# A change to a kernel

A Trainium2 kernel in raw Bass. Each change is traced through the code before it is run; then its result is given, and at the end why.

## The inputs

From the reference program:

~~~python
D_MODEL = 1024
BATCH = 1
SEQ = 512
DEPTH = 2
N_A_LAYERS = DEPTH // 2
N_B_LAYERS = DEPTH - N_A_LAYERS
SSM_EXPAND = 2
D_INNER = SSM_EXPAND * D_MODEL
SSM_HEAD_DIM = 64
SSM_HEADS = D_INNER // SSM_HEAD_DIM
SSM_GROUPS = 4
SSM_STATE = 128
CONV_WIDTH = 4
CHUNK = 256
CONV_DIM = D_INNER + 2 * SSM_GROUPS * SSM_STATE
SSM_IN_DIM = D_INNER + CONV_DIM + SSM_HEADS
MLA_HEADS = 16
QK_NOPE = 64
QK_ROPE = 32
V_HEAD = 64
Q_LORA = 384
KV_LORA = 256
ROPE_BASE = 10000.0
Q_BLOCK = 128
MLA_IN_DIM = Q_LORA + MLA_HEADS * V_HEAD
EPS = 1e-6
DEPTH_2 = 1
CHUNK_2 = 128
A_WIDTH = D_MODEL
A_HEADS = 8
A_HEAD_DIM = A_WIDTH // A_HEADS
B_WIDTH = D_MODEL
B_GROUPS = 16
B_GROUP_DIM = B_WIDTH // B_GROUPS
CONV_WIDTH_2 = 3
D_FF = ((8 * D_MODEL // 3 + 127) // 128) * 128
N_IN = 2 * A_WIDTH + 3 * B_WIDTH + 2 * D_MODEL
_drawn_inputs = setup_inputs
def setup_inputs(seed=0):
    out = dict(first_inputs(seed))
    for name, value in second_inputs(seed + 1).items():
        if name != "x":
            out[name + "_2"] = value
    return out
def setup_inputs(seed=0):
    import zlib
    import numpy as np
    out = dict(_drawn_inputs(seed))
    spreads = {}
    factors = {'g_pre': 3.906,
     'ssm_conv_b': 4.161,
     'ssm_g_out': 6.064,
     'kv_g_in': 8.0,
     'kv_g_latent': 8.0,
     'mla_g_q': 8.0,
     'g_final': 82.313,
     'sgu_norm_2': 100.375,
     'sgu_b_2': 92.041,
     'ffn2_norm_2': 20.116,
     'ssm_D': 2.926,
     'ffn1_norm_2': 8.0,
     'mix_norm_2': 3.879,
     'conv_w_2': 3.138,
     'w_proj_b_2': 3.172}
    for name, (base, spread) in spreads.items():
        noise = np.random.default_rng([zlib.crc32(name.encode()), seed]).standard_normal(out[name].shape)
        drawn = base * np.exp(spread * noise) if base else spread * noise
        out[name] = __import__('jax').numpy.asarray(drawn.astype(out[name].dtype))
    for name, factor in factors.items():
        out[name] = (out[name] * factor).astype(out[name].dtype)
    return out
~~~

## The kernel

This version passes the check below. Parts that the changes do not touch are left out, as marked.

~~~python
from collections import defaultdict
from contextlib import ExitStack
import numpy as np
import concourse.bass as bass
from concourse import mybir
F32 = mybir.dt.float32
F32R = mybir.dt.float32r
BF16 = mybir.dt.bfloat16
I32 = mybir.dt.int32
ACT = mybir.ActivationFunctionType
ALU = mybir.AluOpType
AX = mybir.AxisListType
D = 1024
S = 512
KT = D // 128
EPS = 1e-6
# ... lines 17 to 22 left out
SCALE = 96 ** -0.5
# ... lines 24 to 33 left out
def vec_columns():
    at, out = 0, {}
# ... lines 36 to 81 left out
def ssm_steps():
    steps, due, gates, no = [], [], [], 0
    def tile(n):
        nonlocal no
        no += 1
        now = [x for x in due if x[0] <= no]
        side = []
        for x in now:
# ... lines 90 to 103 stand in the diff
        gates.append(("cgate", n))
        if n < 32:
            wait = 2 if n >= 20 else 3
            due.append((no + wait + (n == 16), ("tok", n - 16)))
        elif n >= 36:
            g = n - 36
            wait = 2 if g else 3
            due.append((no + wait, ("mix", g, 0)))
            due.append((no + wait, ("mix", g, 1)))
            due.append((no + wait + 1, ("mix", g, 2)))
# ... lines 114 to 136 left out
    for q, (one, two) in enumerate(pair_units()):
# ... lines 138 to 142 left out
        if q < 15:
            steps.append(("decay", q + 1))
        unit(two)
        steps.append(("y", q))
    unit(14)
# ... lines 148 to 154 stand in the diff
    for _ in range(4):
        e = np.floor(np.log2(rest))
        c = np.floor(rest / 2.0 ** (e - 7)) * 2.0 ** (e - 7)
        out.append(float(c))
# ... lines 159 to 171 left out
    def up(self):
        self.n += 1
        return self.h
class Waits:
# ... lines 176 to 178 left out
    def wait_ge(self, sem, value):
        if self.met.get(sem.name, 0) < value:
            self.met[sem.name] = value
            self.engine.wait_ge(sem, value)
class Banks:
    def __init__(self):
        self.bank, self.full, self.empty, self.before, self.top = {}, {}, {}, {}, {}
    def place(self, key, bank, full, empty):
        self.bank[key], self.full[key], self.empty[key] = bank, full, empty
        self.before[key] = self.top.get(bank)
        self.top[bank] = key
class Ring:
    def __init__(self, ids):
        self.ids, self.at = ids, 0
    def next(self):
        b = self.ids[self.at % len(self.ids)]
        self.at += 1
        return b
# ... lines 197 to 215 stand in the diff
def build_in(nc, dr, out, top):
    def sem(name):
        return top.enter_context(nc.semaphore(name))
    def sb(name, shape, dt=F32, stack=top):
        return stack.enter_context(nc.sbuf_tensor(name, shape, dt))
# ... lines 221 to 223 left out
    XR = sb("XR", [128, KT, S], F32R)
# ... lines 225 to 231 stand in the diff
    cols, nv = vec_columns()
    vec = sb("vec", [128, nv])
    ident = sb("ident", [128, 128])
    ones = sb("ones", [128, 128])
    identb = sb("identb", [128, 128], BF16)
    mneg = sb("mneg", [128, 128], BF16)
    SV, SS, RN, RQ, RT, RP, GV, GW, GN = [sb(n, [128, 4]) for n in ("SV", "SS", "RN", "RQ", "RT", "RP", "GV", "GW",
                                                                     "GN")]
    gain2 = sb("gain2", [128, KT])
    PB = [top.enter_context(nc.psum_tensor(f"pb{i}", [128, S], F32)) for i in range(8)]
    ph = ExitStack()
    YN = sb("YN", [128, 16, S], F32, ph)
    SZ = [sb(f"SZ{i}", [128, S], F32, ph) for i in range(2)]
# ... lines 245 to 247 left out
    before = sb("before", [128, 128], F32, ph2)
# ... lines 249 to 251 left out
    BC = sb("BC", [128, 2, S], F32, ph2)
# ... lines 253 to 273 left out
    PP = [sb(f"PP{i}", [128, 1280], F32, ph) for i in range(3)]
# ... lines 275 to 280 left out
    craw = [PP[0][:, 0:512], PP[0][:, 512:1024], PP[1][:, 0:512], PP[1][:, 512:1024], PP[2][:, 0:512]]
# ... lines 282 to 309 left out
    X, Kk, C = [SZ[1][:, 128 * i:128 * i + 128] for i in range(3)]
    def col(name, i=0):
        at = cols[name][0] + i
        return vec[:, at:at + 1]
    s_raw = [sem(f"s_raw{i}") for i in range(NR)]
    s_x = [sem(f"s_x{i}") for i in range(KT)]
    s_vec, s_pos, s_bias, s_ws, s_out = sem("s_vec"), sem("s_pos"), sem("s_bias"), sem("s_ws"), sem("s_out")
    s_hi, s_lo, s_unit = sem("s_hi"), sem("s_lo"), sem("s_unit")
# ... lines 318 to 324 stand in the diff
    s_nega, s_cum, s_prior, s_pv = sem("s_nega"), sem("s_cum"), sem("s_prior"), sem("s_pv")
    s_cm, s_hq, s_chh, s_chl = sem("s_cm"), sem("s_hq"), sem("s_chh"), sem("s_chl")
    s_flip, s_nct = sem("s_flip"), sem("s_nct")
    s_u, s_conv, s_silu = sem("s_u"), sem("s_conv"), sem("s_silu")
    s_mix, s_cb, s_tok, s_xd = sem("s_mix"), sem("s_cb"), sem("s_tok"), sem("s_xd")
    s_dec, s_ll, s_mul, s_y, s_yn = sem("s_dec"), sem("s_ll"), sem("s_mul"), sem("s_y"), sem("s_yn")
    s_zed, s_zsilu, s_zg, s_ynorm = sem("s_zed"), sem("s_zsilu"), sem("s_zg"), sem("s_ynorm")
    s_yhi, s_ylo = sem("s_yhi"), sem("s_ylo")
    s_rotarg, s_sin, s_rot = sem("s_rotarg"), sem("s_sin"), sem("s_rot")
    s_craw, s_kr, s_krope, s_ckhi, s_cklo = [sem("s_" + n) for n in ("craw", "kr", "krope", "ckhi", "cklo")]
    s_cqhi, s_cqlo = sem("s_cqhi"), sem("s_cqlo")
    s_rk, s_tq, s_sg, s_sgs, s_v, s_vt = sem("s_rk"), sem("s_tq"), sem("s_sg"), sem("s_sgs"), sem("s_v"), sem("s_vt")
    s_qp, s_kp, s_qe, s_qt, s_kh = sem("s_qp"), sem("s_kp"), sem("s_qe"), sem("s_qt"), sem("s_kh")
    s_sc, s_low, s_exp, s_tot = sem("s_sc"), sem("s_low"), sem("s_exp"), sem("s_tot")
# ... lines 339 to 345 stand in the diff
    s_fin = sem("s_fin")
    seq = unit_order()
    unit = {name: i for i, name in enumerate(seq)}
    steps, last_gates, tail = ssm_steps()
    convs = [x[1] for x in steps if x[0] == "conv"]
# ... lines 351 to 381 stand in the diff
        if what == "tile":
# ... lines 383 to 423 left out
    bk.place("sum kv", 3, (s_sums, sums_no["kv"]), (s_sv, taken["kv"]))
    ring = Ring([4, 5, 6, 0, 1])
    for i, n in enumerate(MLA_ORDER):
        bk.place(("mi", n), ring.next(), whole("mla_in", n), (s_craw, 3 + n) if n < 3 else (s_sg, n - 2))
# ... lines 428 to 438 stand in the diff
        for i in range(4):
            bk.place(("v", hf, i), ring.next(), (s_v, 3 * hf + i + 1) if i < 3 else whole("ukv_v", hf),
                     (s_vt, 4 * hf + i + 1))
# ... lines 442 to 486 left out
    for hf in range(2):
# ... lines 488 to 538 left out
    def _(e):
# ... lines 540 to 547 left out
        def opened(key):
            old = bk.before[key]
            if old is not None:
                w.wait_ge(*bk.empty[old])
            return PB[bk.bank[key]]
        def three(o, r, l, xr, xl, first, last):
# ... lines 554 to 580 stand in the diff
            for t in range(k):
                if t == k - 1 and side is not None:
                    side()
                if ready is not None:
# ... lines 585 to 588 left out
        def ssm_side(what, *m):
# ... lines 590 to 597 left out
            elif what == "flip":
# ... lines 599 to 602 left out
                e.transpose(o[:, 128:256], CM[:, :], ident[:, :]).then_inc(s_flip, 1)
# ... lines 604 to 610 left out
            elif what == "tok":
                t = m[0]
                o = opened(("tok", t))
                w.wait_ge(s_silu, conv_no[16 + t] + 1)
                for i in range(4):
# ... lines 616 to 622 stand in the diff
            w.wait_ge(s_chh, 1)
            w.wait_ge(s_chl, 1)
            for h in (2 * q, 2 * q + 1):
                o = opened(("decay", h))
                e.matmul(o[:, :], pick[:, h:h + 1].to_broadcast([64, 128]), CH[:, :], start=True,
# ... lines 628 to 668 left out
        def latents():
            for k in range(4):
                r, l = take("kv_down", k)
                for t in (2 * k, 2 * k + 1):
                    w.wait_ge(s_xlo, tile_x(1, t))
                    for n in range(3):
                        o = opened(("kd", n)) if t == 0 else PB[n]
                        if t == 7 and n == 2:
                            sums("kv")
                        c = slice(384 * (t % 2) + 128 * n, 384 * (t % 2) + 128 * n + 128)
                        m = three(o[:, :], r[:, c], l[:, c], XR[:, t, :], XL[:, t, :], t == 0, t == 7)
                m.then_inc(s_unit, 1)
            def side(i):
# ... lines 682 to 695 stand in the diff
                tile_of(("mi", n), "mla_in", n, XR, XL, ready=(s_xlo, 16), side=lambda: side(i))
            w.wait_ge(s_cklo, 2)
            for hf in range(2):
                for i in range(4):
                    o = opened(("v", hf, i))
# ... lines 701 to 734 left out
        def turn(o, h, k, at):
# ... lines 736 to 757 left out
        def attention():
# ... lines 759 to 773 left out
            for n in range(8):
                o = opened(("mo", n))
                r, l = take("mla_out", n)
                for t in range(KT):
# ... lines 778 to 780 left out
                    if n == 7 and t < KT - 1:
                        m.then_inc(s_mlo, 1)
                m.then_inc(s_unit, 1)
        def ffn(f):
            name = f"ffn{f + 1}"
# ... lines 786 to 792 stand in the diff
                    spread("first")
                if f == 1 and j == 0:
                    sums("f2")
                if f == 1 and j == 1:
                    spread("f2")
# ... lines 798 to 838 left out
                    tile_of(("ug", j), "mix_in", j, XR, XL)
# ... lines 840 to 853 left out
                tile_of(("mx", n), "mix_out", n, MG[:, 0], MG[:, 1], ready=(s_mglo, 0))
# ... lines 855 to 864 left out
    def _(e):
# ... lines 866 to 876 left out
            e.activation(wr[j % NS][:, 0:width(j)], raw[j % NR][:, 0:width(j)], ACT.Copy).then_inc(s_hi, 1)
# ... lines 878 to 885 stand in the diff
            e.activation(SQ[i][:, :], src, ACT.Square, scale=gain).then_inc(s_sq, 1)
        def x_hi(t, src, gain):
            if gain is None:
                e.activation(XR[:, t, :], src, ACT.Copy).then_inc(s_xhi, 1)
            else:
                e.activation(XR[:, t, :], src, ACT.Copy, scale=gain).then_inc(s_xhi, 1)
        def gate(what, n):
            if what == "cgate":
                i = conv_no[n]
                dst = YN[:, n - 16, :] if n < 32 else BC[:, (n - 32) // 4, :]
# ... lines 896 to 898 left out
                e.activation(dst, CV[i % 2][:, :], ACT.Silu).then_inc(s_silu, 1)
# ... lines 900 to 981 left out
        def latents():
# ... lines 983 to 989 left out
            for t in range(6, KT):
                x_hi(t, H[:, t, :], col("g_pre1", t))
            for i, n in enumerate(MLA_ORDER):
                hi()
                if i == 0:
# ... lines 995 to 1005 stand in the diff
                    e.activation(SG[:, n - 3, :], SG[:, n - 3, :], ACT.Silu).then_inc(s_sgs, 1)
            for hf in range(2):
                hi()
                for i in range(4):
                    w.wait_ge(*bk.full["v", hf, i])
                    w.wait_ge(s_groot, 5)
                    e.activation(VT[:, i, 512 * hf:512 * hf + 512], PB[bk.bank["v", hf, i]][:, :], ACT.Copy,
                                 scale=RT[:, i:i + 1]).then_inc(s_vt, 1)
# ... lines 1014 to 1018 left out
        def attention():
            hi()
            for h in range(18):
# ... lines 1022 to 1032 left out
                if h < 16:
# ... lines 1034 to 1037 left out
                    for i, b, at in ((3, 2, 0), (2, 3, 0), (0, 3, 384), (1, 4, 0)):
                        n = 128 * (i + 1)
                        e.activation(pp[:, POFF[i]:POFF[i] + n], PB[b][:, at:at + n], ACT.Exp, bias=sm[:, 1, i:i + 1],
                                     scale=SCALE, accum_out=sm[:, 2, i:i + 1]).then_inc(s_exp, 1)
# ... lines 1042 to 1060 left out
        def ffn(f, gain):
# ... lines 1062 to 1075 left out
            for c in range(KT):
                for n in range(3):
                    hi()
                after_residual(2 * f + 2, c, ("mx", "fin")[f], 5, gain)
        def second_mixer():
            for hf in range(2):
                for k in range(4):
                    hi()
# ... lines 1084 to 1090 stand in the diff
            for j in range(10):
                if j < 8:
# ... lines 1093 to 1097 left out
                if j < 8:
                    w.wait_ge(s_ug, j + 1)
                    e.activation(UG[:, j, :], UG[:, j, :], ACT.Gelu_apprx_tanh).then_inc(s_ugg, 1)
# ... lines 1101 to 1137 left out
    def _(e):
# ... lines 1139 to 1141 left out
        def lo():
            j = n_lo[0]
            n_lo[0] += 1
            if j >= len(seq):
                return
# ... lines 1147 to 1155 stand in the diff
            e.tensor_tensor(acc[:, :], acc[:, :], SQ[i][:, :], ALU.add).then_inc(s_fold, 1)
        def x_lo(st, t, src, gain):
            w.wait_ge(s_xhi, tile_x(st, t))
            r = XR[:, t, :].bitcast(F32)
            if gain is None:
                e.tensor_tensor(XL[:, t, :], src, r, ALU.subtract).then_inc(s_xlo, 1)
# ... lines 1162 to 1164 left out
        def then(sem_, last):
            return sem_ if last else c.up()
        def newton(dst, done):
            e.tensor_scalar(dst[:, :].bitcast(I32), SV[:, :].bitcast(I32), -0.5, float(0x5F3759DF), ALU.mult,
                            ALU.add).then_inc(c.up(), 1)
            for i in range(3):
                w.wait_ge(c.h, c.n)
                e.scalar_tensor_tensor(out=SS[:, :], in0=dst[:, :], scalar=1.0, in1=dst[:, :], op0=ALU.mult,
                                       op1=ALU.mult).then_inc(c.up(), 1)
                w.wait_ge(c.h, c.n)
                e.scalar_tensor_tensor(out=SS[:, :], in0=SS[:, :], scalar=-0.5, in1=SV[:, :], op0=ALU.mult,
                                       op1=ALU.mult).then_inc(c.up(), 1)
# ... lines 1177 to 1211 stand in the diff
            w.wait_ge(s_rs, 1)
            for q in range(4):
                r, k = slice(32 * q, 32 * q + 32), slice(128 * q, 128 * q + 128)
# ... lines 1215 to 1217 left out
            e.tensor_scalar(DT[:, :], DT[:, :], col("dt_bias"), None, ALU.add).then_inc(c.up(), 1)
# ... lines 1219 to 1222 left out
            e.tensor_scalar(T2[:, :], T1[:, :], 2.0, None, ALU.add).then_inc(c.up(), 1)
            w.wait_ge(c.h, c.n)
            e.reciprocal(T3[:, :], T2[:, :]).then_inc(s_dtrec, 1)
        def gate(what, n):
            if what == "dtsum":
# ... lines 1228 to 1231 left out
                e.tensor_tensor_scan(CM[:, :], T2[:, :], T1[:, :], 0.0, ALU.mult, ALU.add).then_inc(s_cum, 1)
            elif what == "zgate":
                yn = YN[:, n, :]
                w.wait_ge(s_zsilu, n + 1)
# ... lines 1236 to 1247 stand in the diff
                w.wait_ge(*bk.full["prior"])
                e.tensor_copy(prior[:, :], PB[3][:, 0:1]).then_inc(s_pv, 1)
                w.wait_ge(s_pv, 1)
                e.tensor_scalar(CM[:, :], CM[:, :], prior[:, 0:1], None, ALU.add).then_inc(s_cm, 1)
# ... lines 1252 to 1264 left out
            elif what == "mix":
                g, k = m
                n = S - 128 * k
                w.wait_ge(*bk.full["mix", g, k])
                e.tensor_tensor(CB[g % 2][:, OFF[k]:OFF[k] + n], PB[bk.bank["mix", g, k]][:, 0:n], tri[:, 0:n],
                                ALU.mult).then_inc(s_cb, 1)
            elif what == "tok":
# ... lines 1272 to 1276 left out
                    w.wait_ge(s_y, t - 3)
# ... lines 1278 to 1288 stand in the diff
                for t in range(4 * m[0], 4 * m[0] + 4):
                    e.scalar_tensor_tensor(out=YN[:, t, :], in0=YN[:, t, :], scalar=col("g_out", t),
                                           in1=PB[bk.bank[key]][:, :], op0=ALU.mult, op1=ALU.mult).then_inc(s_ynorm, 1)
        def conv(n):
# ... lines 1293 to 1295 left out
            w.wait_ge(s_rs, 1)
            e.tensor_tensor(u[:, 3:3 + S], PB[bk.bank["p", n]][:, :], RS[:, :], ALU.mult).then_inc(s_u, 1)
# ... lines 1298 to 1300 left out
            e.tensor_scalar(cv, u[:, 0:S], col("conv_w", 4 * ch), col("conv_b", ch), ALU.mult, ALU.add).then_inc(c.up(), 1)
            for k in range(1, 4):
                w.wait_ge(c.h, c.n)
                e.scalar_tensor_tensor(out=cv, in0=u[:, k:k + S], scalar=col("conv_w", 4 * ch + k), in1=cv, op0=ALU.mult,
                                       op1=ALU.add).then_inc(then(s_conv, k == 3), 1)
# ... lines 1306 to 1308 left out
        def residual(stage, n, key, half=False):
            w.wait_ge(*bk.full[key])
            o = PB[bk.bank[key]]
            if half:
                e.scalar_tensor_tensor(out=H[:, n, :], in0=o[:, :], scalar=0.5, in1=H[:, n, :], op0=ALU.mult,
                                       op1=ALU.add).then_inc(s_res, 1)
            else:
# ... lines 1316 to 1322 stand in the diff
            w.wait_ge(s_sums, sums_no["g3"])
            e.memset(TB[0:64, :], 1.0)
            w.wait_ge(s_pos, 16)
            e.tensor_copy(X, X.bitcast(I32)).then_inc(c.up(), 1)
            w.wait_ge(c.h, c.n)
            e.tensor_scalar(X, X, col("inv"), None, ALU.mult).then_inc(c.up(), 1)
            for scale in (65536.0, 1.0):
                w.wait_ge(c.h, c.n)
                e.tensor_scalar(Kk, X, 1.0 / (2 * np.pi * scale), MAGIC, ALU.mult, ALU.add).then_inc(c.up(), 1)
# ... lines 1332 to 1355 left out
        def first_mixer():
# ... lines 1357 to 1406 left out
            for u in range(8):
                lo()
                next(pieces, None)
                if u % 2 == 1:
                    n = 4 + u // 2
                    residual(0, n, ("ob", n - 4))
                    after_residual(n, "kv", 1, "kv_g_in")
# ... lines 1414 to 1425 stand in the diff
                lo()
                if i == 0:
                    row_scale("kv")
                    w.wait_ge(s_rs, 2)
                    w.wait_ge(*whole("kv_down", 3))
                    for t in range(2):
                        e.tensor_tensor(craw[t], PB[t][:, :], RS[:, :], ALU.mult).then_inc(s_craw, 1)
                        w.wait_ge(s_ckhi, t + 1)
# ... lines 1434 to 1439 stand in the diff
                    e.tensor_tensor(KH[0][64:96, :], PB[2][64:96, :], TQ[64:96, :], ALU.mult)
                    e.tensor_tensor(Q2[0][64:96, :], PB[2][96:128, :], TQ[96:128, :], ALU.mult).then_inc(s_kr, 1)
                    w.wait_ge(s_kr, 1)
                    e.tensor_tensor(KH[0][64:96, :], KH[0][64:96, :], Q2[0][64:96, :], ALU.add).then_inc(c.up(), 1)
                    w.wait_ge(c.h, c.n)
# ... lines 1445 to 1462 stand in the diff
                    e.tensor_tensor(TQ[:, :], PB[3][:, :], TB[:, :], ALU.mult).then_inc(s_tq, 1)
                o = PB[bk.bank["mi", n]]
                w.wait_ge(*bk.full["mi", n])
                if n < 3:
                    e.tensor_tensor(craw[2 + n], o[:, :], RS[:, :], ALU.mult).then_inc(s_craw, 1)
                    w.wait_ge(s_cqhi, n + 1)
# ... lines 1469 to 1474 stand in the diff
                lo()
        def project(pr, p):
# ... lines 1477 to 1488 left out
            e.tensor_tensor(qt[64:96, :], qt[64:96, :], Q2[p][64:96, :], ALU.add).then_inc(s_qt, 1)
# ... lines 1490 to 1499 left out
        def attention():
# ... lines 1501 to 1533 left out
            e.tensor_tensor(gain2[:, :], vec[:, a:a + KT], vec[:, b:b + KT], ALU.mult).then_inc(s_gain, 1)
            w.wait_ge(s_gain, 1)
            for n in range(8):
# ... lines 1537 to 1540 left out
                residual(1, n, ("mo", n))
# ... lines 1542 to 1579 stand in the diff
            name = f"ffn{f + 1}"
            for j in range(2 * FT):
# ... lines 1582 to 1585 left out
                for i in ((0, 1) if j == 1 else (j,)):
# ... lines 1587 to 1590 left out
                    w.wait_ge(s_rs, 3 if f == 0 else 5)
# ... lines 1592 to 1600 left out
            for n in range(KT):
# ... lines 1602 to 1605 left out
                after_residual(n, ("mx", "fin")[f], 5, gain)
        def second_mixer():
# ... lines 1608 to 1617 stand in the diff
            e.tensor_tensor(vr[:, :], vs[:, :, 0], vs[:, :, 1], ALU.add).then_inc(c.up(), 1)
# ... lines 1619 to 1626 stand in the diff
            for j in range(10):
                if j < 8:
                    lo()
                if j >= 2:
                    k = j - 2
                    o = PB[bk.bank["mt", k]]
                    g1 = G1[k % 3]
                    w.wait_ge(*bk.full["mt", k])
                    w.wait_ge(s_bias, 16)
                    e.scalar_tensor_tensor(out=g1[:, :].rearrange("p (c q) -> p c q", c=4),
                                           in0=o[:, :].rearrange("p (c q) -> p c q", c=4), scalar=col("sgu_norm", k),
                                           in1=BB[:, 128 * k:128 * k + 128].unsqueeze(1).to_broadcast([128, 4, 128]),
                                           op0=ALU.mult, op1=ALU.add).then_inc(s_g1, 1)
# ... lines 1640 to 1647 left out
                    e.tensor_tensor(UG[:, j, :], PB[bk.bank["ug", j]][:, :], RS[:, :], ALU.mult).then_inc(s_ug, 1)
# ... lines 1649 to 1679 left out
            for j in range(8):
# ... lines 1681 to 1692 left out
                e.tensor_tensor(m, m, TP[j % 2][:, 0:S], ALU.add).then_inc(s_mg, 1)
# ... lines 1694 to 1699 left out
        e.memset(RQ[:, :], 0.0).then_inc(s_warm, 1)
# ... lines 1701 to 1705 left out
        for t in range(KT):
# ... lines 1707 to 1714 stand in the diff
        latents()
        attention()
# ... lines 1717 to 1725 stand in the diff
                                   op0=ALU.mult, op1=ALU.mult).then_inc(s_fin, 1)
    @block.gpsimd
    def _(e):
        w = Waits(e)
        c = g_step
        e.memset(ident[:, :], 0.0).then_inc(s_const, 1)
        e.memset(ones[:, :], 1.0).then_inc(s_const, 1)
# ... lines 1733 to 1764 left out
        for k in range(5, 0, -1):
            w.wait_ge(c.h, c.n)
            e.tensor_scalar(T3[:, :], T3[:, :], 1.0 / (2 * k + 1), None, ALU.add).then_inc(c.up(), 1)
            mul(T3, T3, T2)
        w.wait_ge(c.h, c.n)
        e.tensor_scalar(T3[:, :], T3[:, :], 1.0, 2.0, ALU.add, ALU.mult).then_inc(c.up(), 1)
# ... lines 1771 to 1773 left out
        e.tensor_tensor(DT[:, :], T3[:, :], DT[:, :], ALU.add).then_inc(s_dt, 1)
# ... lines 1775 to 1781 stand in the diff
                w.wait_ge(c.h, c.n)
                e.tensor_tensor(GW[:, :], dst[:, :], dst[:, :], ALU.mult).then_inc(c.up(), 1)
                mul(GW, GW, GV)
                w.wait_ge(c.h, c.n)
                e.tensor_scalar(GW[:, :], GW[:, :], -0.5, 1.5, ALU.mult, ALU.add).then_inc(c.up(), 1)
                w.wait_ge(c.h, c.n)
                e.tensor_tensor(dst[:, :], dst[:, :], GW[:, :], ALU.mult).then_inc(s_groot if i == 2 else c.up(), 1)
# ... lines 1789 to 1796 left out
def lay_out(inputs):
# ... lines 1798 to 1810 left out
    up = z["kv_w_up"].reshape(256, 16, 128)
# ... lines 1812 to 1831 left out
    def fold(a):
        return a.reshape(-1, 128).T
# ... lines 1834 to 1865 left out
def kernel(**inputs):
# ... lines 1867 to 1872 left out
    got = r.results[0]["out_0"]
    return np.ascontiguousarray(got.reshape(1024, 512).T).reshape(1, 512, 1024)
~~~

## The check

Each version is built for the chip and then run in the instruction-level simulator with its race detector on. The run must end, and the outputs must be finite and agree with the reference within bounds. A version can fail by a data race, a semaphore race, a deadlock, NaN or inf, wrong values, a read of memory that it has not written, or a refusal by the build. The simulator fills memory that was never written with NaN and refuses most reads of bytes that still belong to an earlier tile.

## Change 1, to the kernel above

~~~diff
--- before.py
+++ after.py
@@ -90,14 +90,13 @@
             due.remove(x)
             side.append(x[1])
             if x[1][0] == "gsum":
-                due.append((no + 1, ("gdiag", x[1][1])))
-            if x[1][0] == "gdiag":
-                due.append((no + 2, ("gscale", x[1][1])))
+                due.append((no + 3, ("gscale", x[1][1])))
         mine = gates[:]
         del gates[:]
         steps.append(("tile", n, mine, side))
         for what, m in mine:
             if what == "zgate" and m % 4 == 3:
+                due.append((no + 1, ("gfold", m // 4)))
                 due.append((no + 2, ("gsum", m // 4)))
     def conv(n):
         steps.append(("conv", n))
@@ -148,7 +147,7 @@
     steps.append(("ysplit", 0))
     steps.append(("ysplit", 1))
     unit(15)
-    tail = {1: [x[1] for x in due] + [("gsum", 3)], 3: [("gdiag", 3)], 5: [("gscale", 3)]}
+    tail = {0: [("gfold", 3)], 1: [x[1] for x in due] + [("gsum", 3)], 5: [("gscale", 3)]}
     return steps, gates, tail
 def turn_pieces():
     rest, out = 2 * np.pi, []
@@ -197,19 +196,18 @@
 class Squares:
     def __init__(self):
         self.slot, self.square, self.folded, self.gone = {}, {}, {}, {}
-        self.n, self.f, self.turn, self.last = 0, 0, 0, [None, None]
-    def add(self, key, fold, first=False):
-        if fold is not None:
-            self.f += 1
-            self.folded[fold] = self.f
+        self.n, self.turn, self.last = 0, 0, [None, None]
+    def add(self, key):
         self.n += 1
         self.square[key] = self.n
-        if not first:
+        if key[1]:
             i = self.turn % 2
             self.turn += 1
             self.slot[key] = i
             self.gone[key] = self.last[i]
             self.last[i] = key
+    def fold(self, key):
+        self.folded[key] = len(self.folded) + 1
 def build(nc, dr, out):
     with ExitStack() as top:
         build_in(nc, dr, out, top)
@@ -225,7 +223,6 @@
     XL = sb("XL", [128, KT, S], F32R)
     H = sb("H", [128, KT, S])
     SQ = [sb(f"SQ{i}", [128, S]) for i in range(2)]
-    DG = sb("DG", [128, 4, 128])
     ACC = sb("ACC", [128, S])
     TB = sb("TB", [128, S])
     RS = sb("RS", [128, S])
@@ -318,7 +315,7 @@
     s_xhi, s_xlo = sem("s_xhi"), sem("s_xlo")
     s_res = sem("s_res")
     s_sq, s_fold, s_sums, s_sv = sem("s_sq"), sem("s_fold"), sem("s_sums"), sem("s_sv")
-    s_groot, s_dg, s_spread, s_rs, s_root = sem("s_groot"), sem("s_dg"), sem("s_spread"), sem("s_rs"), sem("s_root")
+    s_groot, s_root, s_spread, s_rs, s_vroot = [sem("s_" + n) for n in ("groot", "root", "spread", "rs", "vroot")]
     s_const, s_warm = sem("s_const"), sem("s_warm")
     a_step, v_step, g_step = Chain(sem("s_act_step")), Chain(sem("s_dve_step")), Chain(sem("s_pool_step"))
     s_dtev, s_dtabs, s_dtexp, s_dtrec, s_dtrelu, s_dt = [sem("s_dt" + n) for n in ("ev", "abs", "exp", "rec", "relu", "")]
@@ -339,7 +336,7 @@
     s_pwd, s_pwa, s_turn, s_pt = sem("s_pwd"), sem("s_pwa"), sem("s_turn"), sem("s_pt")
     s_val, s_ot, s_gain, s_mlo = sem("s_val"), sem("s_ot"), sem("s_gain"), sem("s_mlo")
     s_hn, s_ga, s_gs, s_up, s_hg, s_hhi, s_hlo = [sem("s_" + n) for n in ("hn", "ga", "gs", "up", "hg", "hhi", "hlo")]
-    s_rn, s_vg, s_vsq, s_vgn, s_ug, s_ugg = [sem("s_" + n) for n in ("rn", "vg", "vsq", "vgn", "ug", "ugg")]
+    s_vg, s_vsq, s_vgn, s_ug, s_ugg = [sem("s_" + n) for n in ("vg", "vsq", "vgn", "ug", "ugg")]
     s_mt, s_g1, s_gu, s_yahi, s_yalo = [sem("s_" + n) for n in ("mt", "g1", "gu", "yahi", "yalo")]
     s_c1, s_mid, s_cwx, s_ybhi, s_yblo = [sem("s_" + n) for n in ("c1", "mid", "cwx", "ybhi", "yblo")]
     s_e, s_es, s_proj, s_mg, s_mghi, s_mglo = [sem("s_" + n) for n in ("e", "es", "proj", "mg", "mghi", "mglo")]
@@ -351,31 +348,30 @@
     conv_no = {n: i for i, n in enumerate(convs)}
     spreads = {n: i for i, n in enumerate(("x", "g0", "g1", "g2", "g3", "kv", "ck", "cq", "both", "first", "mix", "f2",
                                            "fin"))}
-    sums_no = {n: i + 1 for i, n in enumerate(("x", "g0", "g1", "g2", "g3", "kv", "ck0", "ck1", "cq0", "cq1", "cq2",
-                                               "m1", "m2", "mx", "f2", "fin"))}
+    sums_no = {n: i + 1 for i, n in enumerate(("x", "g0", "g1", "g2", "g3", "kv", "ck", "cq", "m1", "m2", "mx", "f2",
+                                               "fin"))}
+    rooted = {n: (s_root, i + 1) for i, n in enumerate(("x", "kv", "first", "both", "mx", "f2", "fin"))}
+    rooted.update({n: (s_groot, i + 1) for i, n in enumerate(("g0", "g1", "g2", "g3", "ck", "cq"))})
+    rooted["mix"] = rooted["mx"]
+    root_of = {"both": RQ, "ck": RT, **{n: GN for n in ("g0", "g1", "g2", "g3", "cq")}}
     taken = {n: i + 1 for i, n in enumerate(("x", "g0", "g1", "g2", "g3", "kv", "ck", "cq", "m", "m2", "mx", "f2", "fin"))}
     def whole(name, n):
         return s_unit, unit[name, n] + 1
     def tile_x(stage, t):
         return 8 * stage + t + 1
+    sizes = {"x": 8, "g0": 4, "g1": 4, "g2": 4, "g3": 4, "kv": 8, "ck": 2, "cq": 3, "m1": 8, "m2": 8, "mx": 8, "f2": 8,
+             "fin": 8}
+    accs = {n: TB if n in ("g1", "g3", "m2") else ACC for n in sizes}
     sq = Squares()
-    for s in ["x"] + [f"g{g}" for g in range(4)] + ["kv"]:
-        size = 4 if s[0] == "g" else 8
-        for c in range(size):
-            sq.add((s, c), (s, c - 1) if c > 1 else None, c == 0)
-    for s in ("ck0", "ck1", "cq0", "cq1", "cq2"):
-        sq.add((s, 0), None)
-    for c in range(8):
-        for s in ("m1", "m2"):
-            sq.add((s, c), (s, c - 1) if c > 1 else None, c == 0)
-    for s in ("mx", "f2", "fin"):
-        for c in range(8):
-            sq.add((s, c), (s, c - 1) if c > 1 else None, c == 0)
+    for s in sizes:
+        for c in range(sizes[s]):
+            for n in {"m1": ("m1", "m2"), "m2": ()}.get(s, (s,)):
+                sq.add((n, c))
+            for n in {"m1": ("m1", "m2"), "m2": ()}.get(s, (s,)):
+                if c:
+                    sq.fold((n, c))
     def sq_gone(key):
-        if key in sq.folded:
-            return s_fold, sq.folded[key]
-        return s_sums, sums_no[key[0]]
-    last_of = {s: max(c for n, c in sq.square if n == s) for s in sums_no}
+        return s_fold, sq.folded[key]
     bk = Banks()
     ring, tring, cring = Ring([0, 1, 4, 5, 6, 7]), Ring([2, 3]), Ring([4, 5])
     for what, n, *more in steps:
@@ -428,11 +424,11 @@
         if i == 0:
             bk.place("spread kv", 3, (s_spread, spreads["kv"] + 1), (s_rs, 2))
         if i == 2:
-            bk.place("sum ck", 7, (s_sums, sums_no["ck1"]), (s_sv, taken["ck"]))
+            bk.place("sum ck", 7, (s_sums, sums_no["ck"]), (s_sv, taken["ck"]))
         if i == 4:
             bk.place("spread ck", 7, (s_spread, spreads["ck"] + 1), (s_rk, 1))
-        if i == 6:
-            bk.place("sum cq", 3, (s_sums, sums_no["cq2"]), (s_sv, taken["cq"]))
+        if i == 8:
+            bk.place("sum cq", 3, (s_sums, sums_no["cq"]), (s_sv, taken["cq"]))
         if i == 10:
             bk.place("spread cq", 3, (s_spread, spreads["cq"] + 1), (s_tq, 1))
     for hf in range(2):
@@ -554,27 +550,21 @@
             e.matmul(o, r, xr, start=first, stop=False)
             e.matmul(o, r, xl, start=False, stop=False)
             return e.matmul(o, l, xr, start=False, stop=last)
-        def token_sums(o, at, acc, held, key):
-            last = last_of[key]
-            if acc is not None:
-                if (key, last - 1) in sq.folded:
-                    w.wait_ge(s_fold, sq.folded[key, last - 1])
-            w.wait_ge(s_sq, sq.square[key, last])
+        def sums(key, at=0, bank=None):
+            b = "sum " + (key if bank is None else bank)
+            o = opened(b) if at == 0 else PB[bk.bank[b]]
+            w.wait_ge(s_fold, sq.folded[key, sizes[key] - 1])
             for i in range(4):
-                c = slice(128 * i, 128 * i + 128)
-                to = o[:, at + i:at + i + 1]
-                if acc is not None:
-                    e.matmul(to, acc[:, c], ones[:, 0:1], start=True, stop=False)
-                m = e.matmul(to, held[:, c], ones[:, 0:1], start=acc is None, stop=True)
+                m = e.matmul(o[:, at + i:at + i + 1], accs[key][:, 128 * i:128 * i + 128], ones[:, 0:1], start=True,
+                             stop=True)
             m.then_inc(s_sums, 1)
-        def sums(key, at=0, bank=None, acc=ACC):
-            o = opened("sum " + (key if bank is None else bank)) if at == 0 else PB[3]
-            token_sums(o, at, acc, SQ[sq.slot[key, last_of[key]]], key)
         def spread(key):
             o = opened("spread " + key)
-            w.wait_ge(s_dg, spreads[key] + 1)
-            e.matmul(o[:, :], ones[:, :], DG[:, :, :].rearrange("p a b -> p (a b)"), start=True,
-                     stop=True).then_inc(s_spread, 1)
+            w.wait_ge(*rooted[key])
+            r4 = root_of.get(key, RN)
+            for i in range(4):
+                m = e.transpose(o[:, 128 * i:128 * i + 128], r4[:, i:i + 1].to_broadcast([128, 128]), ident[:, :])
+            m.then_inc(s_spread, 1)
         def tile_of(key, name, n, xr, xl, k=KT, ready=None, side=None):
             o = opened(key)
             r, l = take(name, n)
@@ -616,7 +606,7 @@
                     f = e.transpose(o[:, 128 * i:128 * i + 128], YN[:, t, 128 * i:128 * i + 128], ident[:, :])
                 f.then_inc(s_tok, 1)
             elif what == "gsum":
-                sums(f"g{m[0]}", acc=(ACC, TB)[m[0] % 2])
+                sums(f"g{m[0]}")
             elif what == "gscale":
                 spread(f"g{m[0]}")
         def decays(q):
@@ -682,14 +672,11 @@
                 if i == 0:
                     spread("kv")
                 if i == 2:
-                    sums("ck0", 0, "ck", None)
-                    token_sums(PB[7], 4, None, SQ[sq.slot["ck1", 0]], "ck1")
+                    sums("ck")
                 if i == 4:
                     spread("ck")
-                if 6 <= i <= 8:
-                    n = i - 6
-                    o = opened("sum cq") if n == 0 else PB[3]
-                    token_sums(o, 4 * n, None, SQ[sq.slot[f"cq{n}", 0]], f"cq{n}")
+                if i == 8:
+                    sums("cq")
                 if i == 10:
                     spread("cq")
             for i, n in enumerate(MLA_ORDER):
@@ -786,7 +773,7 @@
             def side(j):
                 if f == 0 and j == 0:
                     sums("m1", 0, "m")
-                    sums("m2", 4, acc=TB)
+                    sums("m2", 4, "m")
                 if f == 0 and j == 1:
                     spread("both")
                 if f == 0 and j == 2:
@@ -878,8 +865,7 @@
         def square(key, src, gain=1.0):
             i = sq.slot.get(key)
             if i is None:
-                acc = TB if key[0] in ("g1", "g3", "m2") else ACC
-                e.activation(acc[:, :], src, ACT.Square, scale=gain).then_inc(s_sq, 1)
+                e.activation(accs[key[0]][:, :], src, ACT.Square, scale=gain).then_inc(s_sq, 1)
                 return
             if sq.gone[key] is not None:
                 w.wait_ge(*sq_gone(sq.gone[key]))
@@ -995,11 +981,12 @@
                     for t in range(2):
                         w.wait_ge(s_craw, t + 1)
                         w.wait_ge(s_rot, 1)
-                        square((f"ck{t}", 0), craw[t])
+                        square(("ck", t), craw[t])
                         e.activation(CK[:, 0, t, :], craw[t], ACT.Copy, scale=col("kv_g_latent", t)).then_inc(s_ckhi, 1)
                 if n < 3:
                     w.wait_ge(s_craw, 3 + n)
-                    square((f"cq{n}", 0), craw[2 + n])
+                    w.wait_ge(s_sums, sums_no["ck"])
+                    square(("cq", n), craw[2 + n])
                     e.activation(CQ[:, 0, n, :], craw[2 + n], ACT.Copy, scale=col("g_q", n)).then_inc(s_cqhi, 1)
                 else:
                     w.wait_ge(s_sg, n - 2)
@@ -1084,7 +1071,7 @@
                 for i in range(4):
                     part = VG[:, i, 512 * hf:512 * hf + 512]
                     w.wait_ge(*bk.full["vg", hf, i])
-                    w.wait_ge(s_rn, 1)
+                    w.wait_ge(*rooted["mx"])
                     e.activation(part, PB[4 + i][:, :], ACT.Gelu_apprx_tanh, scale=RN[:, i:i + 1]).then_inc(s_vg, 1)
                     w.wait_ge(s_vg, 4 * hf + i + 1)
                     e.activation(SQ[i % 2][:, :], part, ACT.Square, accum_out=vs[:, i, hf:hf + 1]).then_inc(s_vsq, 1)
@@ -1147,9 +1134,9 @@
             w.wait_ge(s_hi, j + 1)
             e.tensor_tensor(wl[j % NS][:, 0:width(j)], raw[j % NR][:, 0:width(j)],
                             wr[j % NS][:, 0:width(j)].bitcast(F32), ALU.subtract).then_inc(s_lo, 1)
-        def fold(key, acc):
+        def fold(*key):
             w.wait_ge(s_sq, sq.square[key])
-            n = sq.folded[key]
+            acc = accs[key[0]]
             if key[1] > 1:
                 w.wait_ge(s_fold, sq.folded[key[0], key[1] - 1])
             i = sq.slot[key]
@@ -1177,35 +1164,21 @@
                 w.wait_ge(c.h, c.n)
                 m = e.scalar_tensor_tensor(out=dst[:, :], in0=SS[:, :], scalar=1.5, in1=dst[:, :], op0=ALU.add,
                                            op1=ALU.mult)
-                m.then_inc(done if i == 2 and done is not None else c.up(), 1)
-        def root(dst, key, n=D, done=None):
+                m.then_inc(done if i == 2 else c.up(), 1)
+        def root(key, n=D):
             w.wait_ge(*bk.full["sum " + key])
             e.tensor_scalar(SV[:, :], PB[3][:, 0:4], 1.0 / n, EPS, ALU.mult, ALU.add).then_inc(s_sv, 1)
             w.wait_ge(s_sv, taken[key])
-            newton(dst, done)
-        def diagonal(key, r4):
-            if spreads[key]:
-                w.wait_ge(s_spread, spreads[key])
-            e.tensor_tensor(DG[:, :, :], ident[:, :].unsqueeze(1).to_broadcast([128, 4, 128]),
-                            r4[:, :].unsqueeze(2).to_broadcast([128, 4, 128]), ALU.mult).then_inc(s_dg, 1)
+            newton(RN, s_root)
         def row_scale(key):
             b = bk.bank["spread " + key]
             w.wait_ge(*bk.full["spread " + key])
             e.tensor_copy(RS[:, :], PB[b][:, :]).then_inc(s_rs, 1)
-        def sum_of(key, n, tiles):
-            b = bk.bank["sum " + key]
+        def sum_of(key, n):
             w.wait_ge(*bk.full["sum " + key])
-            if tiles > 1:
-                got = PB[b][:, 0:4 * tiles].rearrange("p (t i) -> p i t", i=4)
-                e.tensor_reduce(RP[:, :], got, AX.X, ALU.add).then_inc(c.up(), 1)
-                w.wait_ge(c.h, c.n)
-                src = RP[:, :]
-            else:
-                src = PB[b][:, 0:4]
-            roots = ("g0", "g1", "g2", "g3", "ck", "cq").index(key)
-            if roots:
-                w.wait_ge(s_groot, roots)
-            e.tensor_scalar(GV[:, :], src, 1.0 / n, EPS, ALU.mult, ALU.add).then_inc(s_sv, 1)
+            if key != "g0":
+                w.wait_ge(s_groot, rooted[key][1] - 1)
+            e.tensor_scalar(GV[:, :], PB[bk.bank["sum " + key]][:, 0:4], 1.0 / n, EPS, ALU.mult, ALU.add).then_inc(s_sv, 1)
         def softplus():
             b = PB[bk.bank["p", 40]]
             w.wait_ge(*bk.full["p", 40])
@@ -1236,12 +1209,10 @@
                 w.wait_ge(s_yn, n + 1)
                 e.tensor_tensor(yn, yn, SZ[n % 2][:, :], ALU.mult).then_inc(s_zg, 1)
                 if n % 4 >= 2:
-                    fold((f"g{n // 4}", n % 4 - 1), (ACC, TB)[n // 4 % 2])
+                    fold(f"g{n // 4}", n % 4 - 1)
         def side(what, *m):
             if what == "xsum":
-                root(RN, "x")
-                w.wait_ge(c.h, c.n)
-                diagonal("x", RN)
+                root("x")
             elif what == "xscale":
                 row_scale("x")
             elif what == "prior":
@@ -1278,11 +1249,10 @@
                 e.tensor_tensor(XD[:, :, j, :].rearrange("p s (a d) -> p s a d", a=2),
                                 PB[bk.bank["tok", t]][:, :].rearrange("p (s a d) -> p s a d", s=4, a=2),
                                 DTT[:, :, h:h + 2].unsqueeze(3).to_broadcast([128, 4, 2, 64]), ALU.mult).then_inc(s_xd, 1)
+            elif what == "gfold":
+                fold(f"g{m[0]}", 3)
             elif what == "gsum":
-                sum_of(f"g{m[0]}", 512, 1)
-            elif what == "gdiag":
-                w.wait_ge(s_groot, m[0] + 1)
-                diagonal(f"g{m[0]}", GN)
+                sum_of(f"g{m[0]}", 512)
             elif what == "gscale":
                 key = f"spread g{m[0]}"
                 w.wait_ge(*bk.full[key])
@@ -1316,7 +1286,7 @@
                 e.tensor_tensor(H[:, n, :], H[:, n, :], o[:, :], ALU.add).then_inc(s_res, 1)
         def after_residual(n, session, st, gain):
             if n >= 2:
-                fold((session, n - 1), ACC)
+                fold(session, n - 1)
             if gain is not None:
                 x_lo(st, n, H[:, n, :], col(gain, n))
         def rotary():
@@ -1414,12 +1384,12 @@
         def latents():
             for k in range(4):
                 lo()
+                if k == 0:
+                    fold("kv", 7)
                 if k == 3:
                     for i in range(6):
                         x_lo(2, i, H[:, i, :], col("g_pre1", i))
-                    root(RN, "kv")
-                    w.wait_ge(c.h, c.n)
-                    diagonal("kv", RN)
+                    root("kv")
             for t in range(6, KT):
                 x_lo(2, t, H[:, t, :], col("g_pre1", t))
             for i, n in enumerate(MLA_ORDER):
@@ -1434,6 +1404,7 @@
                         e.scalar_tensor_tensor(out=CK[:, 1, t, :], in0=craw[t], scalar=col("kv_g_latent", t),
                                                in1=CK[:, 0, t, :].bitcast(F32), op0=ALU.mult,
                                                op1=ALU.subtract).then_inc(s_cklo, 1)
+                    fold("ck", 1)
                     w.wait_ge(s_rot, 1)
                     e.tensor_tensor(TQ[64:128, :], TB[64:128, :], RS[64:128, :], ALU.mult).then_inc(c.up(), 1)
                     w.wait_ge(c.h, c.n)
@@ -1445,18 +1416,12 @@
                     for k in range(1, 4):
                         e.tensor_copy(KH[k][64:96, :], KH[0][64:96, :]).then_inc(s_krope, 1)
                 if i == 2:
-                    sum_of("ck", 256, 2)
-                if i == 3:
-                    w.wait_ge(s_groot, 5)
-                    diagonal("ck", RT)
+                    sum_of("ck", 256)
                 if i == 4:
                     w.wait_ge(*bk.full["spread ck"])
                     e.tensor_copy(RK[:, :], PB[7][:, :]).then_inc(s_rk, 1)
                 if i == 8:
-                    sum_of("cq", 384, 3)
-                if i == 9:
-                    w.wait_ge(s_groot, 6)
-                    diagonal("cq", GN)
+                    sum_of("cq", 384)
                 if i == 10:
                     w.wait_ge(*bk.full["spread cq"])
                     w.wait_ge(s_krope, 3)
@@ -1469,6 +1434,8 @@
                     e.scalar_tensor_tensor(out=CQ[:, 1, n, :], in0=craw[2 + n], scalar=col("g_q", n),
                                            in1=CQ[:, 0, n, :].bitcast(F32), op0=ALU.mult,
                                            op1=ALU.subtract).then_inc(s_cqlo, 1)
+                    if n:
+                        fold("cq", n)
                 else:
                     e.tensor_tensor(SG[:, n - 3, :], o[:, :], RS[:, :], ALU.mult).then_inc(s_sg, 1)
             for hf in range(2):
@@ -1542,38 +1509,36 @@
                 if n == 7:
                     x_lo(4, n, H[:, n, :], gain2[:, n:n + 1])
                 if n >= 2:
-                    fold(("m1", n - 1), ACC)
-                    fold(("m2", n - 1), TB)
+                    fold("m1", n - 1)
+                    fold("m2", n - 1)
         def ffn_side(f, j):
             if f == 0 and j == 0:
+                fold("m1", 7)
+                fold("m2", 7)
                 w.wait_ge(s_sums, sums_no["m2"])
                 e.tensor_scalar(SV[:, :], PB[3][:, 0:4], 1.0 / D, EPS, ALU.mult, ALU.add).then_inc(s_sv, 1)
                 w.wait_ge(s_sv, taken["m"])
-                newton(RN, None)
-                w.wait_ge(c.h, c.n)
+                newton(RN, s_root)
+                w.wait_ge(*rooted["first"])
                 e.tensor_tensor(RP[:, :], RN[:, :], RN[:, :], ALU.mult).then_inc(c.up(), 1)
                 w.wait_ge(c.h, c.n)
                 e.tensor_tensor(RP[:, :], RP[:, :], PB[3][:, 4:8], ALU.mult).then_inc(s_sv, 1)
                 w.wait_ge(s_sv, taken["m2"])
                 e.tensor_scalar(SV[:, :], RP[:, :], 1.0 / D, EPS, ALU.mult, ALU.add).then_inc(c.up(), 1)
                 w.wait_ge(c.h, c.n)
-                newton(RQ, None)
+                newton(RQ, c.up())
                 w.wait_ge(c.h, c.n)
-                e.tensor_tensor(RQ[:, :], RQ[:, :], RN[:, :], ALU.mult).then_inc(c.up(), 1)
-                w.wait_ge(c.h, c.n)
-                diagonal("both", RQ)
+                e.tensor_tensor(RQ[:, :], RQ[:, :], RN[:, :], ALU.mult).then_inc(s_root, 1)
             if f == 0 and j == 1:
                 row_scale("both")
-                diagonal("first", RN)
             if f == 0 and j == 2:
                 w.wait_ge(*bk.full["spread first"])
                 for n in range(KT):
                     e.scalar_tensor_tensor(out=H[:, n, :], in0=H[:, n, :], scalar=col("g_final", n), in1=PB[3][:, :],
                                            op0=ALU.mult, op1=ALU.mult).then_inc(s_hn, 1)
             if f == 1 and j == 0:
-                root(RN, "f2")
-                w.wait_ge(c.h, c.n)
-                diagonal("f2", RN)
+                fold("f2", 7)
+                root("f2")
             if f == 1 and j == 1:
                 row_scale("f2")
         def ffn(f, gain):
@@ -1608,10 +1573,10 @@
             for hf in range(2):
                 for k in range(4):
                     lo()
+                    if k == 0 and hf == 0:
+                        fold("mx", 7)
                     if k == 3 and hf == 0:
-                        root(RN, "mx", done=s_rn)
-                        w.wait_ge(s_rn, 1)
-                        diagonal("mix", RN)
+                        root("mx")
                     if k == 3 and hf == 1:
                         row_scale("mix")
             w.wait_ge(s_vsq, 8)
@@ -1619,8 +1584,8 @@
             w.wait_ge(c.h, c.n)
             e.tensor_scalar(SV[:, :], vr[:, :], 1.0 / D, EPS, ALU.mult, ALU.add).then_inc(c.up(), 1)
             w.wait_ge(c.h, c.n)
-            newton(RT, s_root)
-            w.wait_ge(s_root, 1)
+            newton(RT, s_vroot)
+            w.wait_ge(s_vroot, 1)
             for i in range(4):
                 m = e.tensor_scalar(VG[:, i, :], VG[:, i, :], RT[:, i:i + 1], None, ALU.mult)
             m.then_inc(s_vgn, 1)
@@ -1707,8 +1672,8 @@
             x_lo(0, t, H[:, t, :], col("g_pre0", t))
         lo()
         lo()
-        for t in range(1, KT - 1):
-            fold(("x", t), ACC)
+        for t in range(1, KT):
+            fold("x", t)
         w.wait_ge(a_step.h, 1)
         e.tensor_scalar(negA[:, :], negA[:, :], -1.0, None, ALU.mult).then_inc(c.up(), 1)
         first_mixer()
@@ -1717,9 +1682,8 @@
         ffn(0, "mix_norm")
         second_mixer()
         ffn(1, None)
-        root(RN, "fin")
-        w.wait_ge(c.h, c.n)
-        diagonal("fin", RN)
+        fold("fin", 7)
+        root("fin")
         w.wait_ge(*bk.full["spread fin"])
         for n in range(KT):
             e.scalar_tensor_tensor(out=H[:, n, :], in0=H[:, n, :], scalar=col("final_norm", n), in1=PB[3][:, :],
@@ -1775,7 +1739,7 @@
         for key, dst in (("g0", GN), ("g1", GN), ("g2", GN), ("g3", GN), ("ck", RT), ("cq", GN)):
             w.wait_ge(s_sv, taken[key])
             if key in ("g1", "g2", "g3"):
-                w.wait_ge(s_dg, spreads[key])
+                w.wait_ge(s_spread, spreads[key])
             e.tensor_scalar(dst[:, :].bitcast(I32), GV[:, :].bitcast(I32), -0.5, float(0x5F3759DF), ALU.mult,
                             ALU.add).then_inc(c.up(), 1)
             for i in range(3):
~~~

### Trace

1. Hunks in order.
- ssm_steps: `gdiag` goes; `gscale` is due at gsum+3; new `gfold` at no+1; tail gets `0: gfold 3`.
- Squares: `add` and `fold` split; chunk 0 has no slot.
- `DG`, `s_dg`, `s_rn` removed; `s_vroot` added.
- `sums_no` shrinks to 13; new `rooted`, `root_of`, `sizes`, `accs`; every chunk above 0 is folded.
- Banks: "sum cq" placed at i == 8.
- PE: `sums` is four matmuls from `accs[key]`; `spread` is four transposes of a broadcast root column.
- ACT: ck and cq squares renamed, a wait on `s_sums`; `rooted["mx"]`.
- DVE: `fold`, `root`, `sum_of` rewritten; last folds added; `diagonal` removed.
- Pool: waits on `s_spread` in place of `s_dg`.

2. Fold numbering against DVE order. The table gives x1..7 = 1..7, g0 8..10, g1 11..13, g2 14..16, g3 17..19, kv 20..26, ck1 27, cq1 28, cq2 29, m1/m2 interleaved 30..43, mx 44..50, f2 51..57, fin 58..64. Can `gfold` g (chunk 3) come after `fold(g+1, 1)`? That fold runs at zgate n = 4(g+1)+2, three zgates later. `gfold` is due one tile later. The lines that place the zgates are left out; the printed `tile` hands the gathered gates to each tile. `fold("kv", 7)` opens `latents`, then ck1 at i == 0, then cq1 and cq2. `fold("m1", 7)`, `fold("m2", 7)` are 42 and 43. The orders match.

3. `s_root` order: x 1, kv 2, `newton(RN, s_root)` 3 ("first"), `RQ*RN ... then_inc(s_root, 1)` 4 ("both"), mx 5, f2 6, fin 7. This equals `rooted`. The mixer's root moved to `s_vroot`, so it adds nothing here. `newton(RQ, c.up())`: `up` runs at the call, before the body. Say c.n = N. It becomes N+1; the first instruction calls `c.up()` again, N+2, and increments the semaphore once. All earlier increments total N, so the semaphore reaches N+1.

4. The next line in `newton` is `w.wait_ge(c.h, c.n)` at i = 0, with c.n = N+2. Can anything else supply the missing increment? `c` on this engine is taken to be `v_step`, the DVE's chain; the binding line is left out, while Pool binds `c = g_step`. The printed `up` is `self.n += 1; return self.h`, with no deferred form. The reserved count is paid only by `m.then_inc(done if i == 2 ...)`, the last instruction of `newton`, which stands behind this wait in the same stream. The passing code called `newton(RQ, None)`, where `c.up()` is evaluated at i == 2. `then(s_conv, k == 3)` also evaluates at its instruction. `Waits.wait_ge` skips only values already met, and N+2 is new. The semaphore stays at N+1, so the DVE stops in `ffn_side(0, 0)`. PE then stops at `spread("both")` on `s_root >= 4`. This is a hang on every schedule that gets this far.

5. What could fail earlier? First the build. The new transpose has input `r4[:, i:i + 1].to_broadcast([128, 128])`, fp32 in SBUF, and output 128 fp32 columns of a PSUM bank. The passing `decays` gives PE a broadcast operand (`pick[:, h:h + 1].to_broadcast([64, 128])`), and `flip` transposes fp32 with `ident`. On a step-0 input to a transpose the Trainium skill does not say, so a refusal stays possible but unshown. The result is out[a, p] = r4[p, i], the same as the former ones·DG product. The Trainium skill, "PSUM — Partial Sum Buffer", states that four transposes in one bank, each clearing bits, are fine because nothing accumulates. Semaphores: two removed, one added. SBUF shrinks.

6. GN reuse. Pool writes GN for g1 after `s_spread >= spreads["g1"]` = 2, which is spread g0; g2 waits for 3, g3 for 4. The increment sits on the last transpose, and the Trainium skill, "TensorE: Matmul & The Clock Gate", states that matmuls complete in program order. For cq there is no such wait. Pool waits `s_sv >= taken["cq"]`, raised by the DVE after `bk.full["sum cq"]`, a PE increment later than spread g3. The chain orders it. Deadlock among groups? Spread g is due three tiles after gsum g and needs Pool's root g, whose own waits on spreads are on earlier ones.

7. RN reuse. `diagonal` took `w.wait_ge(s_spread, ...)` with it. `root("kv")` writes RN, last read by PE in spread x; the DVE passed `row_scale("x")`, which waits on that spread. `newton(RN, s_root)` in `ffn_side` follows `row_scale("kv")`. RT for ck is written by Pool and read after `s_groot >= 5`. Each pair has its wait.

8. ACC for ck. ACT writes ACC at `square(("ck", 0), craw[0])` after `s_craw >= 1`. The DVE raises that after `row_scale("kv")`, which follows spread kv and so `sums("kv")`, the last reader of ACC. ck1 takes an SQ slot and waits on the fold of its former holder. `fold("ck", 1)` waits `s_sq` for ck1, number above ck0 on the same semaphore, so ACC is written. `sums("ck")` waits `s_fold >= 27`.

9. ACC for cq. `w.wait_ge(s_sums, sums_no["ck"])` (7) orders the write of cq0 after PE's read. Does it close a cycle? PE runs `sums("ck")` in `side(2)` of tile i = 2. If cq0 is handled by ACT at i = 0 or 1, ACT blocks before later `hi()` calls that tile 2 may need. `MLA_ORDER` is left out. The passing code summed cq n at i = 6+n, and with two SQ slots cq0 already had to wait on `s_sums` for ck0, also raised in `side(2)`. The new wait for 7 is met at the same point in PE's stream, with `fold("ck", 1)` at DVE i == 0 as the only added condition. No cycle appears.

10. `sums("cq")` in `side(8)` needs fold 29, done by the DVE at the end of the trip with n == 2, after that tile is full. If n == 2 sat at i ≥ 8 this would hang earlier. The passing code summed cq2 in `side(8)`, inside tile 8, needing its square, so n == 2 lies at i ≤ 7. Bank 3: "sum cq" follows "spread kv" as before.

11. g3 and TB. `rotary` waits `s_sums >= sums_no["g3"]` = 5, unchanged, before `memset(TB)`. Whether the tail loop reads key 0 is left out; a missed `gfold 3` would also end in a hang at `sums("g3")`. Whether the PE and ACT side handlers ignore `gfold` is partly left out; PE's printed chain ends without an else. `sums("m2", 4, "m")` now uses `PB[bk.bank["sum m"]]`, which the DVE reads as `PB[3]` in both versions' lines. The four single-column matmuls each start and stop a group, so cleared bits lose nothing.

12. Weighing. Steps 6 to 11 found no unordered access ahead of the first FFN in the printed lines. The broadcast transpose is the one unproven operand at build time. The fault of step 4 is certain: `newton(RQ, c.up())` raises the chain's count one ahead of its increments, and the first inner wait asks for a value only a later DVE instruction can give. The version should build, run up to `ffn_side(0, 0)` and hang there.

Verdict before the run: it deadlocks (chance of passing: 2 in 100).

### Result

The version deadlocked.

~~~text
DeadlockException: Deadlock detected!
simulate(): machine quiescent with 54 timeline(s) still parked — deadlock:
  core 0 I-10917: parked on SemWait { wait: SyncWait { sync_type: semaphore, id: 205, ant_name: Some("s_ga"), wait_mode: sem_ge_imm, wait_value: Some(1), wait_reg: None }, receive_overhead_ns: 8 }
  core 0 I-13512: parked on SemWait { wait: SyncWait { sync_type: semaphore, id: 135, ant_name: Some("s_dve_step"), wait_mode: sem_ge_imm, wait_value: Some(147), wait_reg: None }, receive_overhead_ns: 7 }
[cut]
~~~

## Trying a fix

Step 4 found this fault. The message fits it: `s_dve_step` is parked at 147, likely its N+2, while `s_ga` at 1 likely waits behind it. The message is cut. A repair must count the last increment at its own instruction; no other printed call reserves early.

~~~diff
--- before.py
+++ after.py
@@ -1165,5 +1165,5 @@
                 m = e.scalar_tensor_tensor(out=dst[:, :], in0=SS[:, :], scalar=1.5, in1=dst[:, :], op0=ALU.add,
                                            op1=ALU.mult)
-                m.then_inc(done if i == 2 else c.up(), 1)
+                m.then_inc(done if i == 2 and done is not None else c.up(), 1)
         def root(key, n=D):
             w.wait_ge(*bk.full["sum " + key])
@@ -1527,5 +1527,5 @@
                 e.tensor_scalar(SV[:, :], RP[:, :], 1.0 / D, EPS, ALU.mult, ALU.add).then_inc(c.up(), 1)
                 w.wait_ge(c.h, c.n)
-                newton(RQ, c.up())
+                newton(RQ, None)
                 w.wait_ge(c.h, c.n)
                 e.tensor_tensor(RQ[:, :], RQ[:, :], RN[:, :], ALU.mult).then_inc(s_root, 1)
~~~

With `None`, `newton` calls `c.up()` once per instruction, so every wait on `c.n` is met by an earlier increment and `RQ` reaches `s_root` 4. No semaphore, buffer or other count changes. The remaining risk is a second fault behind the hang: folds and reuse of `ACC`, `TB` and `RN` in both FFNs, the second mixer and the final norm. The printed orders there agree, and the build already accepted the broadcast transpose. Chance of passing: 86 in 100.

The patched version passed the check.

The run confirms that with both hunks the program ends with values within bounds; neither hunk ran alone, and the patched version was not run on a chip. The patch cures the fault: the tenth increment of `newton(RQ, None)` takes its count where it is issued. It adds no wait and gives up no other part of the change. The try's "must" is too strict: a semaphore of its own passed as `done`, with a wait on that semaphore after the call, would also keep the chain's count level with its increments. The try's two uses of "likely" rest on left-out lines: the binding of `c` and the `s_ga` wait.

## Why change 1 failed

The rule comes from the code: a wait on `c.n` may ask only for increments that do not stand behind it in the same stream, so the count must not rise early across such a wait. Before the change, `newton(RQ, None)` and the test `done is not None` kept to it, since `c.up()` was evaluated at the last instruction. A chip would hang too (not run): the Trainium skill, "Debugging Trainium Hangs", lists unsatisfiable semaphore waits as a cause of hangs.

The trace in hindsight. Steps 3 and 4 decided it, and the wait on `s_dve_step` agrees with the guess that `c` is `v_step`, whose binding was left out. The patched version keeps every other line, so the broadcast transpose of step 5 builds and gives values within bounds in the simulator. That pass also settles, for the check, the doubts resting on left-out lines: zgate placement (step 2), `MLA_ORDER` (steps 9, 10), tail key 0 and the `gfold` handlers (step 11). Step 4's claim that PE stops at `spread("both")` is not shown by the printed part of the message. Step 6's "three tiles after gsum g" is false for g3: `tail` puts its `gsum` at key 1 and its `gscale` at key 5; the order that the step argues from still holds. The trace named no second fault, and the run showed none.

To carry over. In raw Bass with a build-time counter that mirrors a semaphore, check any change that passes a counting call such as `c.up()` as an argument to a helper: it runs before the helper's body, so a wait on that counter inside the helper, ahead of the instruction that carries the reserved increment, asks for an increment that only a later instruction of the same engine gives.
